# A change to a kernel

A Trainium2 kernel in raw Bass. Each change is traced through the code before it is run; then its result is given, and at the end why.

## The inputs

From the reference program:

~~~python
D_MODEL = 1024
BATCH = 1
SEQ = 512
DEPTH = 1
HEAD_DIM = 64
D_ATTN = D_MODEL // 2
D_RWKV = D_MODEL - D_ATTN
D_MIX = D_ATTN + D_RWKV
N_ATTN_HEADS = D_ATTN // HEAD_DIM
N_RWKV_HEADS = D_RWKV // HEAD_DIM
DILATED_BRANCHES = ((128, 1), (512, 4), (2048, 16))
Q_BLOCK = 128
LORA_DECAY = 32
LORA_AAA = 32
LORA_MV = 32
LORA_GATE = 96
D_FF = 4 * D_MODEL
NORM_EPS = 1e-6
GN_EPS = 64e-5
N_SHIFT = 3 * D_RWKV + LORA_DECAY + LORA_AAA + LORA_GATE
N_COLS_FIRST = 3 * D_ATTN + N_SHIFT
N_COLS_REST = N_COLS_FIRST + LORA_MV
N_ATTN_HEADS_2 = 8
ATTN_WIDTH = N_ATTN_HEADS_2 * HEAD_DIM
POOL_WIDTH = D_MODEL - ATTN_WIDTH
POOL_WINDOWS = (2, 4, 8, 16)
N_POOL_GROUPS = len(POOL_WINDOWS)
POOL_GROUP = POOL_WIDTH // N_POOL_GROUPS
IN_WIDTH = 3 * ATTN_WIDTH + POOL_WIDTH
MOBA_BLOCK = 256
MOBA_TOPK = 3
QUERY_CHUNK = 32
D_FF_2 = 4 * D_MODEL
EPS = 1e-6
_drawn_inputs = setup_inputs
def setup_inputs(seed=0):
    out = dict(first_inputs(seed))
    for name, value in second_inputs(seed + 1).items():
        if name != "x":
            out[name + "_2"] = value
    return out
def setup_inputs(seed=0):
    import zlib
    import numpy as np
    out = dict(_drawn_inputs(seed))
    spreads = {}
    factors = {'decay_up': 4.921,
     'aaa_a0': 3.62,
     'gn_w': 3.133,
     'gn_b': 8.0,
     'norm_mix_2': 7.107,
     'pool_scale_2': 21.851,
     'norm_mlp_2': 19.055,
     'norm_final_2': 7.401}
    for name, (base, spread) in spreads.items():
        noise = np.random.default_rng([zlib.crc32(name.encode()), seed]).standard_normal(out[name].shape)
        drawn = base * np.exp(spread * noise) if base else spread * noise
        out[name] = __import__('jax').numpy.asarray(drawn.astype(out[name].dtype))
    for name, factor in factors.items():
        out[name] = (out[name] * factor).astype(out[name].dtype)
    return out
~~~

## The kernel

This version passes the check below. Parts that the changes do not touch are left out, as marked.

~~~python
from contextlib import ExitStack
import numpy as np
import concourse.bass as bass
from concourse import mybir
F32 = mybir.dt.float32
F32R = mybir.dt.float32r
I32 = mybir.dt.int32
ALU = mybir.AluOpType
ACT = mybir.ActivationFunctionType
AX = mybir.AxisListType.X
P = 128
S = 512
TT = S // P
D = 1024
KT = D // P
# ... lines 16 to 24 left out
GW = 256
# ... lines 26 to 44 left out
def program(nc, a, out):
    with ExitStack() as ctx:
# ... lines 47 to 65 left out
        w_raw = sb("w_raw", [P, 2, KT, GW])
        w_hi = sb("w_hi", [P, 2, KT, GW], F32R)
        w_lo = sb("w_lo", [P, 2, KT, GW], F32R)
# ... lines 69 to 170 left out
        block_hi = w_hi[:, :, :, :].rearrange("q s k n -> q (s k n)")
        block_lo = w_lo[:, :, :, :].rearrange("q s k n -> q (s k n)")
# ... lines 173 to 186 left out
        names = (
            "consts_built", "page_loaded", "page_turned", "par_ready", "lora_loaded", "wpool_loaded",
            "gain_loaded", "part_squared", "pre_ready", "sd_ready", "x_rows_ready", "hn_ready", "rows_turned", "slot_free",
            "yg_ready", "hhi_ready",
            "hlo_ready", "w_hi_ready", "w_lo_ready", "mm_done", "tile_evacuated", "shifted", "squared", "square_f32",
# ... lines 192 to 200 left out
            "wb_hi", "wb_lo", "half_hi", "half_lo", "d_hi", "s_sum", "u_ready", "c_added", "a_ready", "t_sum", "t_pool", "t_hi", "t_lo",
            "out_ready", "stored",
        )
        sm = {n: sem(n) for n in names}
        w_in = [sem("w_in_even"), sem("w_in_odd")]
# ... lines 206 to 218 left out
        G_LORA, G_RKV, G_QK1, G_V1, G_OUT1, G_FFN1 = 0, 1, 7, 11, 13, 17
        T_LORA, T_RKV, T_QK1, T_V1, T_OUT1, T_FFN1 = 0, 2, 14, 22, 26, 34
        G_U2, G_IN2, G_OUT2, G_FFN2 = 49, 51, 57, 61
# ... lines 222 to 226 left out
        N_MIX1, N_FFN1, N_MIX2, N_FFN2 = range(4)
# ... lines 228 to 235 left out
        def group(b, q, u):
            return (G_FFN1, G_FFN2)[b] + 8 * q + u
# ... lines 238 to 254 left out
        def raw(g, part):
            k, j = ((0, 0), (1, 0), (0, 1), (1, 1))[part]
            return w_raw[:, g % 2, KH * k:KH * (k + 1), j * P:(j + 1) * P]
# ... lines 258 to 262 left out
        def rows(c):
            return slice(c * P, (c + 1) * P)
        def cols_of(g):
            return slice(g * GW, (g + 1) * GW)
        def landed(g):
            twice = (G_IN2 + n for n, (kind, p) in enumerate(IN2) if kind == "qk")
            return 16 * (g // 2 + 1 + sum(t <= g and t % 2 == g % 2 for t in twice))
# ... lines 270 to 281 left out
        def _(sp):
            def load(g, src, i=None, per=0, n=GW):
                if not (i is None and g < 2):
                    sp.wait_ge(sm["w_lo_ready"], at(g - 1, i, per))
                sp.dma_start(w_raw[:, g % 2, :, 0:n], src.rearrange("(k p) n -> p k n", p=P))\
                    .then_inc(w_in[g % 2], 16)
# ... lines 288 to 353 left out
            for c in range(2):
                load(G_U2 + c, w2[:, 1536 + c * GW:1536 + (c + 1) * GW])
            for n, (kind, p) in enumerate(IN2):
# ... lines 357 to 359 left out
                else:
                    sp.wait_ge(sm["w_lo_ready"], g - 1)
                    for k in range(2):
                        columns = slice(k * 512 + p * P, k * 512 + (p + 1) * P)
                        sp.dma_start(w_raw[:, g % 2, :, k * P:(k + 1) * P], w2[:, columns].rearrange("(k q) n -> q k n", q=P))\
                            .then_inc(w_in[g % 2], 16)
            for n in range(4):
                g, half, columns = G_OUT2 + n, (n + 1) % 2, slice(n // 2 * 512, n // 2 * 512 + 512)
                sp.wait_ge(sm["w_lo_ready"], g - 1)
                sp.dma_start(wide(w_raw, g), a["w_out_2"][0][half * 512:(half + 1) * 512, columns].rearrange("(k q) n -> q k n", q=P))\
                    .then_inc(w_in[g % 2], 16)
# ... lines 371 to 378 left out
        def _(pe):
            mm = nc.tensor.matmul
            def product(g, tile, banks, hb, hi, lo, first=True, last=True, i=None, per=0, tper=0, between=None,
                        lower=None):
                pe.wait_ge(sm["w_lo_ready"], at(g + 1, i, per))
                for j in range(2):
# ... lines 385 to 387 left out
                    for k in range(KT):
                        if lower is not None and j == 0:
                            pe.wait_ge(sm["hlo_ready"], lower + k + 1)
                        whi = w_hi[:, g % 2, k, j * P:(j + 1) * P]
                        wlo = w_lo[:, g % 2, k, j * P:(j + 1) * P]
                        mm(o, whi, hi[:, hb + k, :], start=first and k == 0, stop=False)
                        mm(o, whi, lo[:, hb + k, :], start=False, stop=False)
                        m = mm(o, wlo, hi[:, hb + k, :], start=False, stop=last and k == KT - 1)
# ... lines 396 to 404 left out
            def product_natural(g, tile):
                for c in range(2):
                    pe.wait_ge(sm["w_lo_ready"], g + c + 1)
                    for b in range(2):
                        t = tile + 2 * c + b
                        pe.wait_ge(sm["tile_evacuated"], t - 3)
                        for q in range(2):
                            o = ps[:, t % 4, q * GW:(q + 1) * GW]
                            tok = slice((2 * b + q) * P, (2 * b + q + 1) * P)
                            for k in range(KT):
                                whi, wlo = w_hi[:, (g + c) % 2, k, :], w_lo[:, (g + c) % 2, k, :]
# ... lines 416 to 419 left out
            def row_product(o, tok, g, hb, hi, lo, first, last, own=True, ks=range(KT)):
                for k in ks:
                    whi, wlo = w_hi[:, g % 2, k, :], w_lo[:, g % 2, k, :]
                    mm(o, hi[:, hb + k, tok], whi, start=first and own and k == ks[0], stop=False, skip_group_check=True)
                    mm(o, hi[:, hb + k, tok], wlo, start=False, stop=False, skip_group_check=True)
                    m = mm(o, lo[:, hb + k, tok], whi, start=False, stop=last and k == ks[-1], skip_group_check=True)
                return m
            def natural_group(g, tile, hb, hi, lo, first=True, last=True, i=None, per=0, tper=0):
                pe.wait_ge(sm["w_lo_ready"], at(g + 1, i, per))
                for b in range(2):
                    if first:
                        pe.wait_ge(sm["tile_evacuated"], at(tile + b - 3, i, tper))
                    for q in range(2):
                        m = row_product(ps[:, (tile + b) % 4, q * GW:(q + 1) * GW], rows(2 * b + q), g, hb, hi, lo, first, last,
                                        own=q == 0)
                    m.then_inc(sm["mm_done"], 1)
            def turn_rows(n, c):
                pe.wait_ge(sm["hn_ready"], 4 * n + c + 1)
                if c > 1:
                    pe.wait_ge(sm["hlo_ready"], H_NORM[n] + 2 * c - 2)
                for k in range(KT):
                    m = nc.tensor.transpose(ps[:, 4 + 2 * (c % 2) + k // 4, k % 4 * P:(k % 4 + 1) * P],
                                            hn[c % 2][:, k * P:(k + 1) * P], ident[:, :])
                    if k % 4 == 3:
                        m.then_inc(sm["rows_turned"], 1)
            def last_pair(n, g, tile, part):
                for c, late in ((0, 0), (1, 0), (0, 1), (1, 1), (2, 0), (3, 0), (2, 1), (3, 1)):
                    if c == 0:
                        pe.wait_ge(sm["w_lo_ready"], g + late + 1)
                    if not late:
                        pe.wait_ge(sm["tile_evacuated"], tile + c - 3)
                    m = part(c, late)
                    if late:
                        m.then_inc(sm["mm_done"], 1)
                    elif c == 3:
                        m.then_inc(sm["slot_free"], 1)
                    if n is not None and (c, late) == (3, 0):
                        turn_rows(n, 0)
                    if n is not None and (c, late) == (2, 1):
                        turn_rows(n, 1)
            def half_tokens(n, o, w, half):
                for k in range(KT):
                    if k % 4 == 0:
                        pe.wait_ge(sm["hlo_ready"], H_NORM[n] + 4 * half + 3 + k // 4)
                    tok = slice(2 * half * P, 2 * (half + 1) * P)
                    whi, wlo = w(w_hi, k), w(w_lo, k)
                    mm(o[:, tok], whi, h_hi[:, k, tok], start=k == 0, stop=False)
                    mm(o[:, tok], whi, h_lo[:, k, tok], start=False, stop=False)
                    m = mm(o[:, tok], wlo, h_hi[:, k, tok], start=False, stop=k == KT - 1)
                return m
            def first_tiles(n, g, tile):
                for half in range(2):
                    for c in range(2):
                        for j in range(2):
                            t = tile + 2 * c + j
                            if half == 0:
                                if j:
                                    pe.wait_ge(sm["w_lo_ready"], g + c + 1)
                                else:
                                    pe.wait_ge(sm["half_lo"], 2 * n + c - 1)
                                pe.wait_ge(sm["tile_evacuated"], t - 3)
# ... lines 481 to 489 stand in the diff
                g, tile, n = group(b, q, u), tile_at(b, q, u), seventh(b, q, u)
                low, high = slice(0, 2 * P), slice(2 * P, 4 * P)
                rhs = ((h_hi[:, 0:KH, low], h_lo[:, 0:KH, low]), (h_hi[:, KH:KT, low], h_lo[:, KH:KT, low]),
                       (th[:, 1, :, :], tl[:, 1, :, :]), (th[:, 0, :, :], tl[:, 0, :, :]), (th[:, 2, :, :], tl[:, 2, :, :]),
                       (h_hi[:, KH:KT, high], h_lo[:, KH:KT, high]), (th[:, 3, :, :], tl[:, 3, :, :]))
                def one(x, r, begin):
                    hi, lo = rhs[x]
                    o = region(b, q, u, r)
                    for k in range(KH):
                        whi, wlo = blocks(block_hi, u, x)[:, k, :], blocks(block_lo, u, x)[:, k, :]
                        mm(o, whi, hi[:, k, :], start=begin and k == 0, stop=False, skip_group_check=True)
                        mm(o, whi, lo[:, k, :], start=False, stop=False, skip_group_check=True)
                        m = mm(o, wlo, hi[:, k, :], start=False, stop=k == KH - 1, skip_group_check=True)
                    m.then_inc(sm["mm_done"], 1)
                pe.wait_ge(sm["tile_evacuated"], tile - 3)
                pe.wait_ge(sm["wb_lo"], block_at(b, q, u, A11))
                one(A11, 0, True)
                if u == 0:
                    pe.wait_ge(sm["tile_evacuated"], tile - 2)
                one(A12, 1, True)
                pe.wait_ge(sm["wb_lo"], block_at(b, q, u, SUM2))
                if (q, u) == (1, 0):
                    pe.wait_ge(sm["t_lo"], 4 * b + 4)
                pe.wait_ge(sm["u_ready"], 3 * n + 1)
                one(SUM2, 0, False)
                pe.wait_ge(sm["wb_lo"], block_at(b, q, u, SUM1))
                if u == 0:
                    pe.wait_ge(sm["tile_evacuated"], tile - 1)
                one(SUM1, 2, True)
                pe.wait_ge(sm["w_lo_ready"], g + 1)
                pe.wait_ge(sm["u_ready"], 3 * n + 2)
                one(SUM3, 0, False)
                pe.wait_ge(sm["wb_lo"], block_at(b, q, u, SUM4))
                if u == 0:
                    pe.wait_ge(sm["tile_evacuated"], tile)
                one(SUM4, 3, True)
                pe.wait_ge(sm["wb_lo"], block_at(b, q, u, A22))
                pe.wait_ge(sm["u_ready"], 3 * n + 3)
                one(A22, 0, False)
            def ffn(b, n, after_norm):
                for q in range(4):
                    if q == 0:
                        first_tiles(n, group(b, 0, 0), tile_at(b, 0, 0))
                        for u in (2, 3):
                            t = tile_at(b, 0, u)
                            product(group(b, 0, u), t, [(t + j) % 4 for j in range(2)], 0, h_hi, h_lo)
                    for u in seven(q):
                        seven_products(b, q, u)
                    g, tile, squares = group(b, q, 4), tile_at(b, q, 4), 4 + square_at(b, q, 0)
                    pe.wait_ge(sm["w_lo_ready"], g + 1)
                    for ks in (range(0, 6), range(6, 8)):
                        pe.wait_ge(sm["squared"], squares + ks[-1] + 1)
                        for c in range(TT):
                            if c % 2 == 0 and ks[0] == 0:
                                pe.wait_ge(sm["tile_evacuated"], tile + c // 2 - 3)
# ... lines 545 to 560 left out
            pe.wait_ge(sm["w_lo_ready"], 1)
# ... lines 562 to 573 left out
            def lora(p):
# ... lines 575 to 579 left out
                c = slice(p * P, (p + 1) * P)
                for m in range(2):
                    low = slice(32 * m, 32 * m + 32)
# ... lines 583 to 604 left out
            def tok(i, c):
                return slice(i * P + c * CH, i * P + (c + 1) * CH)
            half = (slice(0, CH), slice(CH, P))
# ... lines 608 to 778 left out
            def out_part(u, k0, k1):
                g, b = G_OUT1 + u // 2, u % 2
                pe.wait_ge(sm["w_lo_ready"], g + 1)
# ... lines 782 to 908 left out
            def channels(n, base):
                g, tile = G_IN2 + n, T_IN2 + 2 * n
                pe.wait_ge(sm["w_lo_ready"], g + 1)
                for j in range(2):
                    pe.wait_ge(sm["tile_evacuated"], tile + j - 3)
                    o = ps[:, (tile + j) % 4, :]
                    for k in range(KT):
                        whi, wlo = (w[:, g % 2, k, j * P:(j + 1) * P] for w in (w_hi, w_lo))
# ... lines 917 to 923 left out
            def tokens(n, base):
                g, tile = G_IN2 + n, T_IN2 + 2 * n
                pe.wait_ge(sm["w_lo_ready"], g + 1)
# ... lines 927 to 936 left out
            def mixed_step(o, c, g, hi, lo, k, first, last):
                whi, wlo = wide(w_hi, g)[:, k, :], wide(w_lo, g)[:, k, :]
                mm(o, hi[:, k, rows(c)], whi, start=first, stop=False)
                mm(o, hi[:, k, rows(c)], wlo, start=False, stop=False)
                return mm(o, lo[:, k, rows(c)], whi, start=False, stop=last)
# ... lines 942 to 947 left out
            def in_and_attention():
# ... lines 949 to 958 left out
                pe.wait_ge(sm["w_lo_ready"], g + 1)
# ... lines 960 to 962 left out
                    for k in range(HP):
                        m = mixed_step(ps[:, (T_OUT2 + c) % 4, :], c, g, m_hi, m_lo, k, k == 0, False)
                        if c % 2 and k == HP - 1:
                            m.then_inc(sm["mm_done"], 1)
                        if k % 2:
                            tick(32 + 2 * c + k // 2)
                g += 1
                pe.wait_ge(sm["w_lo_ready"], g + 1)
                for k in range(HP):
                    pe.wait_ge(sm["hlo_ready"], H_OUT2 + HP + k + 1)
                    for c in range(TT):
                        m = mixed_step(ps[:, (T_OUT2 + c) % 4, :], c, g, h_hi, h_lo, k, False, k == HP - 1)
                        if c % 2 and k == HP - 1:
                            m.then_inc(sm["mm_done"], 1)
                        if c % 2:
                            tick(40 + 2 * k + c // 2)
            for j in range(4):
                out_part(j, HP, KT)
            out_pair(N_FFN1, G_OUT1 + 2, T_OUT1 + 4)
            ffn(0, N_FFN1, N_MIX2)
            first_tiles(N_MIX2, G_U2, T_U2)
            in_and_attention()
            last_pair(N_FFN2, G_OUT2 + 2, T_OUT2 + 4, mixed_rows)
            ffn(1, N_FFN2, None)
        @blk.scalar
        def _(act):
            af = nc.scalar.activation
            def split(g, i=None, per=0, n=GW):
                act.wait_ge(w_in[g % 2], at(landed(g), i, 8 * per))
                if not (i is None and g < 2):
                    act.wait_ge(sm["mm_done"], at(done(g - 1), i, 2 * per))
                af(w_hi[:, g % 2, :, 0:n], w_raw[:, g % 2, :, 0:n], ACT.Copy).then_inc(sm["w_hi_ready"], 1)
            def evacuate(g, j, tile, dst, i=None, per=0, func=ACT.Copy, scale=1.0, bank=None):
                act.wait_ge(sm["mm_done"], at(done(g) + j + 1, i, 2 * per))
                af(dst, ps[:, tile % 4 if bank is None else bank, :], func, scale=scale).then_inc(sm["tile_evacuated"], 1)
            def part(src, c, g):
                act.drain()
                af(hn[c % 2][:, 0:src.shape[-1]], src, ACT.Square, accum_out=ssq[:, c, g:g + 1]).then_inc(sm["part_squared"], 1)
            def root(c):
                act.drain()
                if c == 0:
                    roots[0] += 1
                    act.wait_ge(sm["pre_ready"], roots[0])
                af(sd[:, c:c + 1], ssq[:, c, 3:4], ACT.Sqrt, bias=pre[:, c:c + 1], scale=1.0 / D).then_inc(sm["sd_ready"], 1)
            def second_root(n, c):
                act.wait_ge(sm["x_rows_ready"], 4 * (n - 1) + c + 1)
                af(hn[c % 2], xn[:, c, :], ACT.Square, accum_out=ssq[:, c, 0:1])
                act.drain()
                af(sd[:, TT + c:TT + c + 1], ssq[:, c, 0:1], ACT.Sqrt, bias=eps[:, 0:1], scale=1.0 / D).then_inc(sm["sd_ready"], 1)
            def upper(n, c):
                for b in range(2):
                    act.wait_ge(sm["rows_turned"], 8 * n + 2 * c + b + 1)
                    af(h_hi[:, 4 * b:4 * b + 4, rows(c)], by_k(ps[:, 4 + 2 * (c % 2) + b, :]), ACT.Copy).then_inc(sm["hhi_ready"], 1)
            roots = [0]
            def split_half(g, j):
# ... lines 1018 to 1028 stand in the diff
                if twice:
                    second_root(n, 0)
                last(1)
# ... lines 1032 to 1052 stand in the diff
                act.wait_ge(sm["mm_done"], block_free(b, q, u, n + count - 1))
                return af(blocks(block_hi, u, n, count), src, ACT.Copy)
            def upper_a(b, q, u):
                g = group(b, q, u)
                act.wait_ge(w_in[g % 2], landed(g))
                block_upper(b, q, u, A11, w_raw[:, g % 2, :, 0:P], 2).then_inc(sm["wb_hi"], 1)
            def upper_sum(b, q, u, n):
                act.wait_ge(sm["s_sum"], 4 * seventh(b, q, u) + {SUM1: 1, SUM2: 2, SUM3: 3, SUM4: 4}[n])
                src = {SUM1: S1, SUM2: S2, SUM3: raw(group(b, q, u), 2), SUM4: S4}[n]
                block_upper(b, q, u, n, src).then_inc(sm["w_hi_ready" if n == SUM3 else "wb_hi"], 1)
            def upper_a22(b, q, u):
                g = group(b, q, u)
                act.wait_ge(w_in[g % 2], landed(g))
                block_upper(b, q, u, A22, raw(g, 3)).then_inc(sm["wb_hi"], 1)
            def copied(b, q, u, step):
                at_, (product, j, n) = square_at(b, q, u), ((A11, 0, 0), (SUM2, 0, 1), (SUM3, 1, 1))[step]
                act.wait_ge(sm["mm_done"], done(group(b, q, u)) + product + 1)
                act.wait_ge(sm["squared"], at_ + j + 1)
                af(half_slot(b, q, u, j, n), region(b, q, u, 0), ACT.Copy).then_inc(sm["u_ready"], 1)
            def rest(b, q, u):
                act.wait_ge(sm["mm_done"], done(group(b, q, u)) + A22 + 1)
                af(half_slot(b, q, u, 1, 0), region(b, q, u, 0), ACT.Relu)
            def positive(b, q, u, j):
                if j == 0:
                    act.wait_ge(sm["c_added"], 4 * seventh(b, q, u) + 4)
                    o = tmp[:, 2 * (u % 2), :]
                else:
                    o = half_slot(b, q, u, 1, 1)
                af(o, o, ACT.Relu).then_inc(sm["tile_evacuated"], 1)
            def square_high(u, j):
                act.drain()
                af(a_hi[:, 2 * u + j, :], tmp[:, 2 * (u % 2) + j, :], ACT.Square).then_inc(sm["a_ready"], 1)
            def first_up(b, u, j):
                act.wait_ge(sm["squared"], square_at(b, 0, u) + j + 1)
                evacuate(group(b, 0, u), j, tile_at(b, 0, u) + j, tmp[:, 2 * (u % 2) + j, :], func=ACT.Relu)
            def upper_t(b, n):
                src, count = ((tf1[:, 1], 3), (tf1[:, 0], 2), (tf2[:, 0], 1), (tf2[:, 1], 2))[n]
                if n < 2:
                    act.wait_ge(sm["t_sum"], 3 * b + count)
                else:
                    act.wait_ge(sm["t_pool"], 2 * b + count)
                af(th[:, (1, 0, 2, 3)[n]], src, ACT.Copy).then_inc(sm["t_hi"], 1)
            def down_upper(g, half):
                act.wait_ge(w_in[g % 2], landed(g))
                act.wait_ge(sm["mm_done"], done(g - 1) + 2 * half + 2)
                k = slice(KH * half, KH * (half + 1))
                m = af(w_hi[:, g % 2, k, :], w_raw[:, g % 2, k, :], ACT.Copy)
                m.then_inc(sm["w_hi_ready" if half else "d_hi"], 1)
            def up(b, q, u):
                if u == 0:
                    upper_a22(b, q, u)
                    upper_sum(b, q, u, SUM3)
                else:
                    rest(b, q, u - 1)
                    if u < 3:
                        upper_a22(b, q, u + 1)
# ... lines 1109 to 1282 left out
            def carried(i, b):
                act.wait_ge(sm["f_done"], i + 1)
                for e in range(2):
                    q = slice(64 * e, 64 * e + 64)
# ... lines 1287 to 1442 left out
                act.wait_ge(sm["mm_done"], 2 * G_OUT1 + 4 + c + 1)
                part(ps[:, (T_OUT1 + 4 + c) % 4, :], c, 3)
            norm_pair(N_FFN1, G_FFN1, last_out1, True)
            tile = ffn(0)
            def last_down1(c):
                act.wait_ge(sm["tile_evacuated"], tile + c + 1)
                part(tbuf[:, c % 2, :], c, 3)
            norm_pair(N_MIX2, G_U2, last_down1, True)
            for c in range(2):
                if c:
                    split(G_U2 + c + 1)
                for j in range(2):
                    evacuate(G_U2 + c, j, T_U2 + 2 * c + j, uT[:, 2 * c + j, :])
            in_and_attention()
            act.wait_ge(sm["tile_evacuated"], T_OUT2 + 4)
            split(G_OUT2 + 3)
            for c in range(TT):
                part(xn[:, c, 0:2 * GW], c, 0)
            def last_out2(c):
                act.wait_ge(sm["tile_evacuated"], T_OUT2 + 4 + c + 1)
                part(xn[:, c, 2 * GW:4 * GW], c, 3)
            norm_pair(N_FFN2, G_FFN2, last_out2, False)
            tile = ffn(1)
            for c in range(TT):
                act.wait_ge(sm["tile_evacuated"], tile + c + 1)
                part(xn[:, c, 2 * GW:4 * GW], c, 3)
                root(c)
        @blk.vector
        def _(dve):
            v = nc.vector
            def split(g, i=None, per=0, n=GW):
                dve.wait_ge(sm["w_hi_ready"], at(g + 1, i, per))
                v.tensor_tensor(w_lo[:, g % 2, :, 0:n], w_raw[:, g % 2, :, 0:n], w_hi[:, g % 2, :, 0:n].bitcast(F32),
                                ALU.subtract).then_inc(sm["w_lo_ready"], 1)
            def lower(h, k, src):
                dve.wait_ge(sm["hhi_ready"], h + k + 1)
                v.tensor_tensor(h_lo[:, k, :], src, h_hi[:, k, :].bitcast(F32), ALU.subtract).then_inc(sm["hlo_ready"], 1)
            def inverse(at_, count):
                dve.wait_ge(sm["sd_ready"], count)
                v.reciprocal(sd[:, at_:at_ + 1], sd[:, at_:at_ + 1])
                dve.drain()
            def scaled_rows(c, at_, dst):
                return v.scalar_tensor_tensor(out=dst, in0=xn[:, c, :], scalar=sd[:, at_:at_ + 1], in1=gpre,
                                              op0=ALU.mult, op1=ALU.mult)
            def lower_rows(n, c):
                for b in range(2):
                    dve.wait_ge(sm["hhi_ready"], H_NORM[n] + 2 * c + b + 1)
                    v.tensor_tensor(h_lo[:, 4 * b:4 * b + 4, rows(c)], by_k(ps[:, 4 + 2 * (c % 2) + b, :]),
                                    h_hi[:, 4 * b:4 * b + 4, rows(c)].bitcast(F32), ALU.subtract).then_inc(sm["hlo_ready"], 1)
            H_NORM = (H_MIX1, H_FFN1, H_MIX2, H_FFN2)
            def sums_ready(count, parts):
                dve.wait_ge(sm["part_squared"], count)
                v.tensor_reduce(pre[:, :], ssq[:, :, 0:parts], AX, ALU.add)
                dve.drain()
                v.tensor_scalar(pre[:, :], pre[:, :], 1.0 / D, RMS_EPS, ALU.mult, ALU.add).then_inc(sm["pre_ready"], 1)
            def lower_half(n, c, g):
# ... lines 1499 to 1504 stand in the diff
                    v.scalar_tensor_tensor(out=xn[:, c, :], in0=yw[:, c, :], scalar=sd[:, c:c + 1], in1=xn[:, c, :],
                                           op0=ALU.mult, op1=ALU.add).then_inc(sm["x_rows_ready"], 1)
                def normed(c, count):
                    inverse(TT + c, sums + count)
                    scaled_rows(c, TT + c, hn[c % 2]).then_inc(sm["hn_ready"], 1)
                last(0)
                residual(0, 1)
                normed(0, 2)
                last(1)
                residual(1, 3)
                normed(1, 4)
                lower_half(n, 0, g)
# ... lines 1517 to 1528 stand in the diff
                def normed(c):
                    inverse(c, sums + c + 1)
                    scaled_rows(c, c, hn[c % 2]).then_inc(sm["hn_ready"], 1)
                last(0)
                normed(0)
                last(1)
                normed(1)
                lower_half(n, 0, g)
# ... lines 1537 to 1546 stand in the diff
                return v.tensor_tensor(blocks(block_lo, u, n, count), src, blocks(block_hi, u, n, count).bitcast(F32), ALU.subtract)
            def lower_block(b, q, u, n):
                g = group(b, q, u)
                src = {A11: w_raw[:, g % 2, :, 0:P], SUM1: S1, SUM2: S2, SUM3: raw(g, 2), SUM4: S4, A22: raw(g, 3)}[n]
                if n == SUM3:
                    dve.wait_ge(sm["w_hi_ready"], g + 1)
                    block_lower(u, n, src).then_inc(sm["w_lo_ready"], 1)
                else:
                    dve.wait_ge(sm["wb_hi"], block_at(b, q, u, n))
                    block_lower(u, n, src, 2 if n == A11 else 1).then_inc(sm["wb_lo"], 1)
            def down_lower(b, q, half):
                g = group(b, q, 4)
                if half:
                    dve.wait_ge(sm["w_hi_ready"], g + 1)
                else:
                    dve.wait_ge(sm["d_hi"], 3 * b + q)
                k = slice(KH * half, KH * (half + 1))
                m = v.tensor_tensor(w_lo[:, g % 2, k, :], w_raw[:, g % 2, k, :], w_hi[:, g % 2, k, :].bitcast(F32), ALU.subtract)
                if half:
                    m.then_inc(sm["w_lo_ready"], 1)
            def added(b, q, u, step):
                n, j, half, r = ((A12, 0, 0, 1), (SUM1, 0, 1, 2), (SUM3, 1, 1, 2), (SUM4, 0, 1, 3))[step]
                dve.wait_ge(sm["mm_done"], done(group(b, q, u)) + n + 1)
                if step < 3:
                    dve.wait_ge(sm["u_ready"], 3 * seventh(b, q, u) + step + 1)
                else:
                    dve.drain()
                o = half_slot(b, q, u, j, half)
                v.tensor_tensor(o, o, region(b, q, u, r), ALU.add).then_inc(sm["c_added"], 1)
            def square_low(b, q, u, j):
                at_ = square_at(b, q, u) + j
                dve.wait_ge(sm["a_ready"], at_ + 1)
                dve.wait_ge(sm["square_f32"], at_ + 1)
                v.tensor_tensor(a_lo[:, 2 * u + j, :], hsq[:, j, :], a_hi[:, 2 * u + j, :].bitcast(F32), ALU.subtract)\
                    .then_inc(sm["squared"], 1)
            def sums_t():
                def banks(k):
                    return [(slice(c * P, (c + 1) * P), by_k(ps[:, 4 + 2 * c + k, :])) for c in range(2)]
                for tok, o in banks(1):
                    m = v.tensor_tensor(tf2[:, 0, :, tok], o, h_hi[:, 0:KH, 2 * P + tok.start:2 * P + tok.stop].bitcast(F32),
                                        ALU.subtract)
                m.then_inc(sm["t_sum"], 1)
                for tok, o in banks(0):
                    v.tensor_tensor(tf1[:, 0, :, tok], o, h_hi[:, 0:KH, tok].bitcast(F32), ALU.subtract)
                dve.drain()
                v.tensor_tensor(tf1[:, 0], tf1[:, 0], h_lo[:, 0:KH, 0:2 * P].bitcast(F32), ALU.subtract).then_inc(sm["t_sum"], 1)
                dve.drain()
                for tok, o in banks(1):
                    m = v.tensor_tensor(tf1[:, 1, :, tok], o, tf1[:, 0, :, tok], ALU.subtract)
                m.then_inc(sm["t_sum"], 1)
            def lower_t(b, n):
                src, at_ = ((tf1[:, 1], 1), (tf1[:, 0], 0), (tf2[:, 0], 2), (tf2[:, 1], 3))[n]
                dve.wait_ge(sm["t_hi"], 4 * b + n + 1)
                v.tensor_tensor(tl[:, at_], src, th[:, at_].bitcast(F32), ALU.subtract).then_inc(sm["t_lo"], 1)
            def up(b, q, u):
                if u == 0:
# ... lines 1603 to 1632 left out
            def add_rows(dst, tile, g, j, columns):
                dve.wait_ge(sm["mm_done"], done(g) + j + 1)
                o = dst[:, 2 * j:2 * j + 2, columns]
# ... lines 1636 to 1710 left out
            def shift(slot, dst, mu):
                v.tensor_tensor(hn_odd[:, slot * S:(slot + 1) * S], zraw[:, slot, 0:S], zraw[:, slot, 1:S + 1], ALU.subtract)
# ... lines 1713 to 1881 left out
            for i in range(NB):
                for l in range(nl):
# ... lines 1884 to 1890 left out
                    if l < nl - 1:
                        t = Tm[:, :, :].rearrange("q (e p) t -> q e (p t)", e=2)
                        v.tensor_tensor(t, t, dt, ALU.subtract).then_inc(sm["t_ready"], 1)
# ... lines 1894 to 1896 left out
                    else:
                        r = Rm[i % 2][:, :, :].rearrange("q (e p) t -> q e (p t)", e=2)
                        v.tensor_tensor(r, r, dt, ALU.subtract).then_inc(sm["r_final"], 1)
# ... lines 1900 to 1931 left out
            def lower_mix(p, src):
                dve.wait_ge(sm["hhi_ready"], H_OUT2 + HP + p + 1)
                v.tensor_tensor(h_lo[:, p, :], src, h_hi[:, p, :].bitcast(F32), ALU.subtract).then_inc(sm["hlo_ready"], 1)
# ... lines 1935 to 1945 left out
            def window(g):
# ... lines 1947 to 1955 left out
                v.scalar_tensor_tensor(out=uT[:, g, 16:S], in0=total[:, 16:S], scalar=2.0 ** -(g + 1), in1=uT[:, g, 16:S],
                                       op0=ALU.mult, op1=ALU.subtract)
                dve.drain()
                v.tensor_tensor(uT[:, g, 0:16], early[:, :], uT[:, g, 0:16], ALU.subtract).then_inc(sm["window_ready"], 1)
# ... lines 1960 to 1979 left out
            norm_twice(N_FFN1, G_FFN1, S_FFN1, last_out1)
            g, tile = ffn(0)
            def last_down1(c):
# ... lines 1983 to 1988 left out
                columns = slice(2 * GW, 4 * GW)
                v.tensor_tensor(tbuf[:, c % 2, :], yw[:, c, columns], ps[:, (tile + c) % 4, :], ALU.add)\
                    .then_inc(sm["tile_evacuated"], 1)
                dve.drain()
                v.tensor_tensor(yw[:, c, columns], tbuf[:, c % 2, :], gpost[:, columns], ALU.mult)
            norm_twice(N_MIX2, G_U2, S_MIX2, last_down1)
            split(G_U2 + 2)
# ... lines 1996 to 2005 left out
            for g in range(4):
                dve.wait_ge(sm["hhi_ready"], H_OUT2 + g + 1)
                v.scalar_tensor_tensor(out=m_lo[:, g, :], in0=ps[:, 6 + g % 2, :], scalar=cols("pool_scale_2", g),
                                       in1=m_hi[:, g, :].bitcast(F32), op0=ALU.mult, op1=ALU.subtract).then_inc(sm["hlo_ready"], 1)
# ... lines 2010 to 2027 left out
            norm_once(N_FFN2, G_FFN2, S_FFN2, last_out2)
# ... lines 2029 to 2037 left out
        def _(pool):
# ... lines 2039 to 2085 left out
            for l in range(len(LEVELS), 0, -1):
                g_.tensor_tensor(big_mask[:, l, :], big_mask[:, l, :], big_mask[:, l - 1, :], ALU.subtract)
                pool.drain()
            g_.tensor_tensor(big_mask[:, 0, :], big_mask[:, 0, :], ident[:, :], ALU.subtract)
            pool.drain()
            for c in range(2):
                q = slice(c * CH, (c + 1) * CH)
# ... lines 2093 to 2097 left out
            for p in range(HP):
                pool.wait_ge(sm["cum_ready"], p + 1)
                g_.tensor_tensor(lx, tmp[:, 3, :], kap[:, p, :], ALU.subtract).then_inc(sm["lx_ready"], 1)
# ... lines 2101 to 2123 left out
            def first_inverse(i):
# ... lines 2125 to 2129 left out
                g_.tensor_tensor(Rm[i % 2][:, :, :], spread(identc[:, :]), Rm[i % 2][:, :, :], ALU.subtract).then_inc(sm["r0_ready"], 1)
# ... lines 2131 to 2135 left out
            def root(i):
                pool.wait_ge(sm["var_ready"], i + 1)
                g_.tensor_tensor(yrs[:, :], var[:, :], mhalf[:, :], ALU.pow).then_inc(sm["yrs_ready"], 1)
# ... lines 2139 to 2152 left out
            for i in range(NB):
# ... lines 2154 to 2162 left out
                if i:
                    root(i - 1)
                if i + 1 < NB:
                    level(i + 1, 0)
                    level(i + 1, 1)
            shifted_output(NB - 2)
            shifted_output(NB - 1)
            pool.drain()
            def sums_s(b, q, u):
                g, n = group(b, q, u), seventh(b, q, u)
                pool.wait_ge(w_in[g % 2], landed(g))
                if n:
                    pool.wait_ge(sm["wb_lo"], block_at(*before(b, q, u), SUM1))
                g_.tensor_tensor(S1, raw(g, 2), raw(g, 3), ALU.add).then_inc(sm["s_sum"], 1)
                pool.drain()
                g_.tensor_tensor(S2, S1, raw(g, 0), ALU.subtract).then_inc(sm["s_sum"], 1)
                g_.tensor_tensor(raw(g, 2), raw(g, 0), raw(g, 2), ALU.subtract).then_inc(sm["s_sum"], 1)
            def last_sum(b, q, u):
                g, n = group(b, q, u), seventh(b, q, u)
                if n:
                    pool.wait_ge(sm["wb_lo"], block_at(*before(b, q, u), SUM4))
                pool.drain()
                g_.tensor_tensor(S4, raw(g, 1), S2, ALU.subtract).then_inc(sm["s_sum"], 1)
            def before(b, q, u):
                if u:
                    return b, q, u - 1
                return (b, q - 1, 3) if q > 1 else (b - 1, 3, 3)
            def square_f32(b, q, u, j):
                pool.wait_ge(sm["tile_evacuated"], tile_at(b, q, u) + j + 1)
                pool.wait_ge(sm["squared"], square_at(b, q, u) + j + 3)
                x = tmp[:, 2 * (u % 2) + j, :]
                g_.tensor_tensor(hsq[:, j, :], x, x, ALU.mult).then_inc(sm["square_f32"], 1)
            def ffn(b, n):
                pool.wait_ge(sm["t_sum"], 3 * b + 1)
                t3, t4 = tf2[:, 0], tf2[:, 1]
                g_.tensor_tensor(t3, t3, h_lo[:, 0:KH, 2 * P:4 * P].bitcast(F32), ALU.subtract).then_inc(sm["t_pool"], 1)
                square_f32(b, 0, 0, 0)
                pool.wait_ge(sm["t_sum"], 3 * b + 3)
                g_.tensor_tensor(t4, h_hi[:, KH:KT, 0:2 * P].bitcast(F32), tf1[:, 1], ALU.subtract)
                pool.drain()
                g_.tensor_tensor(t4, t4, h_lo[:, KH:KT, 0:2 * P].bitcast(F32), ALU.add).then_inc(sm["t_pool"], 1)
                square_f32(b, 0, 0, 1)
                for u in range(1, 4):
                    square_f32(b, 0, u, 0)
                    square_f32(b, 0, u, 1)
                for q in range(1, 4):
                    sums_s(b, q, 0)
                    last_sum(b, q, 0)
                    sums_s(b, q, 1)
                    for u in range(4):
                        if u < 3:
                            last_sum(b, q, u + 1)
                        if u:
                            square_f32(b, q, u - 1, 0)
                            square_f32(b, q, u - 1, 1)
                        if u < 2:
# ... lines 2219 to 2233 stand in the diff
                    if j + u == 0:
                        pool.wait_ge(sm["gain_loaded"], 80)
# ... lines 2236 to 2242 stand in the diff
            pool.drain()
            for g in range(4):
                g_.tensor_copy(rcnt[:, g, :], early[:, :].bitcast(I32))
            pool.drain()
            for g in range(4):
                m = g_.tensor_scalar(rcnt[:, g, :], rcnt[:, g, :], float(2 ** (g + 1)), None, ALU.min)
            m.then_inc(sm["consts_built"], 1)
# ... lines 2250 to 2256 stand in the diff
        "w_ffn_down", "norm_mix_2", "w_in_2", "w_pool_2", "pool_scale_2", "w_out_2", "norm_mlp_2", "w_up_2", "w_down_2",
        "norm_final_2")
def kernel(**inputs):
    import concourse.bacc as bacc
    from concourse.bass_utils import run_bass_kernel_spmd
    nc = bacc.Bacc("TRN2", target_bir_lowering=False, num_devices=1)
    arrays, handles = {}, {}
    for name in _INS:
        array = np.ascontiguousarray(inputs[name])
        arrays[name + "_dram"] = array
        handles[name] = nc.dram_tensor(name + "_dram", array.shape, mybir.dt.from_np(array.dtype), kind="ExternalInput").ap()
    out = nc.dram_tensor("out_dram", (1, S, D), F32, kind="ExternalOutput").ap()
    program(nc, handles, out)
    return run_bass_kernel_spmd(nc, [arrays], core_ids=[0]).results[0]["out_dram"]
~~~

## The check

Each version is built for the chip and then run in the instruction-level simulator with its race detector on. The run must end, and the outputs must be finite and agree with the reference within bounds. A version can fail by a data race, a semaphore race, a deadlock, NaN or inf, wrong values, a read of memory that it has not written, or a refusal by the build. The simulator fills memory that was never written with NaN and refuses most reads of bytes that still belong to an earlier tile. The race detector takes semaphore waits and drains, with what follows from them, as order. Queue order serves between TensorE's matmuls and transposes, except in the row-tile case below; on another engine it does not order a compute instruction's write after an earlier compute instruction's read, whatever the distance. It also counts as data races, when nothing orders them, two engines on one PSUM bank and 32-partition quadrant, reads included; two matmuls from different row tiles of one tiling mode into one bank and quadrant; and two Pool instructions in which different Q7 cores both read or both write the same 16 partitions, the cores being counted from each operand's start partition. A wait on an engine's compute instruction covers its earlier compute instructions. Most reads of SBUF or PSUM bytes last written under another tensor's name are refused, padding included.

## Change 1, to the kernel above

~~~diff
--- before.py
+++ after.py
@@ -481,9 +481,8 @@
                             m = half_tokens(n, ps[:, t % 4, :], lambda x, k: x[:, (g + c) % 2, k, j * P:(j + 1) * P], half)
                             if half == 1:
                                 m.then_inc(sm["mm_done"], 1)
-                            if half == 0 and (c, j) == (0, 1):
+                            if half == 0 and (c, j) == (1, 0):
                                 turn_rows(n, 2)
-                            if half == 0 and (c, j) == (1, 0):
                                 turn_rows(n, 3)
             H_NORM = (H_MIX1, H_FFN1, H_MIX2, H_FFN2)
             def seven_products(b, q, u):
@@ -1018,11 +1017,6 @@
                 columns = slice(j * P, (j + 1) * P)
                 af(w_hi[:, g % 2, :, columns], w_raw[:, g % 2, :, columns], ACT.Copy)\
                     .then_inc(sm["w_hi_ready" if j else "half_hi"], 1)
-            def split_freed(n, g):
-                act.wait_ge(w_in[g % 2], landed(g))
-                act.wait_ge(sm["slot_free"], n)
-                split_half(g, 0)
-                split_half(g, 1)
             def norm_pair(n, g, last, twice):
                 last(0)
                 root(0)
@@ -1032,21 +1026,23 @@
                 root(1)
                 if twice:
                     second_root(n, 1)
-                split_freed(n, g)
+                act.wait_ge(w_in[g % 2], landed(g))
+                act.wait_ge(sm["slot_free"], n)
+                split_half(g, 0)
+                split_half(g, 1)
                 upper(n, 0)
                 upper(n, 1)
                 last(2)
                 root(2)
+                last(3)
+                root(3)
                 act.wait_ge(w_in[(g + 1) % 2], landed(g + 1))
                 act.wait_ge(sm["mm_done"], done(g))
                 split_half(g + 1, 0)
-                last(3)
-                root(3)
                 if twice:
                     second_root(n, 2)
+                    second_root(n, 3)
                 split_half(g + 1, 1)
-                if twice:
-                    second_root(n, 3)
                 upper(n, 2)
                 upper(n, 3)
             def block_upper(b, q, u, n, src, count=1):
@@ -1499,6 +1495,11 @@
                 dve.wait_ge(sm["half_hi"], 2 * n + c - 1)
                 v.tensor_tensor(w_lo[:, g % 2, :, 0:P], w_raw[:, g % 2, :, 0:P], w_hi[:, g % 2, :, 0:P].bitcast(F32),
                                 ALU.subtract).then_inc(sm["half_lo"], 1)
+            def lower_rest(g):
+                dve.wait_ge(sm["w_hi_ready"], g + 1)
+                columns = slice(P, 2 * P)
+                v.tensor_tensor(w_lo[:, g % 2, :, columns], w_raw[:, g % 2, :, columns], w_hi[:, g % 2, :, columns].bitcast(F32),
+                                ALU.subtract).then_inc(sm["w_lo_ready"], 1)
             def norm_twice(n, g, sums, last):
                 def residual(c, count):
                     inverse(c, sums + count)
@@ -1517,12 +1518,13 @@
                 lower_rows(n, 0)
                 lower_rows(n, 1)
                 last(2)
+                last(3)
                 residual(2, 5)
                 lower_half(n, 1, g + 1)
-                last(3)
+                residual(3, 6)
                 normed(2, 7)
-                residual(3, 6)
                 normed(3, 8)
+                lower_rest(g + 1)
                 lower_rows(n, 2)
                 lower_rows(n, 3)
             def norm_once(n, g, sums, last):
@@ -1537,10 +1539,11 @@
                 lower_rows(n, 0)
                 lower_rows(n, 1)
                 last(2)
+                last(3)
                 normed(2)
                 lower_half(n, 1, g + 1)
-                last(3)
                 normed(3)
+                lower_rest(g + 1)
                 lower_rows(n, 2)
                 lower_rows(n, 3)
             def block_lower(u, n, src, count=1):
@@ -2219,15 +2222,14 @@
                             sums_s(b, q, u + 2)
                     square_f32(b, q, 3, 0)
                     square_f32(b, q, 3, 1)
-            def other_halves(n, g):
-                for c in range(2):
-                    pool.wait_ge(sm["w_hi_ready"], g + c + 1)
-                    pool.wait_ge(sm["half_lo"], 2 * n + c - 1)
-                    columns = slice(P, 2 * P)
-                    g_.tensor_tensor(w_lo[:, (g + c) % 2, :, columns], w_raw[:, (g + c) % 2, :, columns],
-                                     w_hi[:, (g + c) % 2, :, columns].bitcast(F32), ALU.subtract).then_inc(sm["w_lo_ready"], 1)
+            def other_half(n, g):
+                pool.wait_ge(sm["w_hi_ready"], g + 1)
+                pool.wait_ge(sm["half_lo"], 2 * n - 1)
+                columns = slice(P, 2 * P)
+                g_.tensor_tensor(w_lo[:, g % 2, :, columns], w_raw[:, g % 2, :, columns],
+                                 w_hi[:, g % 2, :, columns].bitcast(F32), ALU.subtract).then_inc(sm["w_lo_ready"], 1)
             pool.nop().then_inc(sm["squared"], 4)
-            other_halves(N_FFN1, G_FFN1)
+            other_half(N_FFN1, G_FFN1)
             ffn(0, N_FFN1)
             for j in range(2):
                 for u in range(2):
@@ -2236,7 +2238,7 @@
                     pool.wait_ge(sm["part_squared"], Q_MIX2 + 4 * j + 2 * u + 2)
                     o = yw[:, 2 * u:2 * u + 2, cols_of(j)]
                     g_.tensor_tensor(o, o, gpost[:, cols_of(j)].unsqueeze(1).broadcast_to([P, 2, GW]), ALU.mult).then_inc(sm["yg_ready"], 1)
-            other_halves(N_MIX2, G_U2)
+            other_half(N_MIX2, G_U2)
             pool.wait_ge(sm["tile_evacuated"], T_U2 + 1)
             pool.dma_start(wpool[:, :, :], a["w_pool_2"][0].rearrange("g c d -> c g d")).then_inc(sm["wpool_loaded"], 16)
             g_.iota(early[:, :].bitcast(I32), pattern=[[1, 16]], base=1, channel_multiplier=0)
@@ -2250,7 +2252,7 @@
             for h in range(H):
                 m = g_.tensor_scalar(bias[:, h, :], delta[:, :], float(2.0 ** (-8.0 * (h + 1) / H)), None, ALU.mult)
             m.then_inc(sm["bias_built"], 1)
-            other_halves(N_FFN2, G_FFN2)
+            other_half(N_FFN2, G_FFN2)
             ffn(1, N_FFN2)
 _INS = ("x", "norm_mix_pre", "norm_mix_post", "norm_ffn_pre", "norm_ffn_post", "w_in_first", "mu_shift", "attn_out_gain",
         "decay_w0", "decay_up", "aaa_a0", "aaa_up", "gate_up", "k_k", "k_a", "r_k", "gn_w", "gn_b", "w_out", "w_ffn_up",
~~~

### Trace

1. The hunks, in order.
- PE `first_tiles`: `turn_rows(n, 2)` moves from after (half 0, c 0, j 1) to after (half 0, c 1, j 0), next to `turn_rows(n, 3)`. It touches `hn`, PSUM banks 4 to 7 and `rows_turned`.
- ACT `split_freed` is inlined into `norm_pair`, keeping both its waits.
- ACT `norm_pair`: `last(3)`, `root(3)` move ahead of `split_half(g + 1, 0)`, and `second_root(n, 3)` ahead of `split_half(g + 1, 1)`. It touches `hn`, `ssq`, `sd`, `sd_ready`, `half_hi`, `w_hi_ready`.
- DVE gains `lower_rest(g)`, which writes the second 128 columns of `w_lo` and increments `w_lo_ready`.
- DVE `norm_twice` and `norm_once`: `last(3)` moves earlier, `residual(3, 6)` goes ahead of `normed(2, 7)`, and `lower_rest(g + 1)` is added before `lower_rows(n, 2)`.
- Pool: `other_halves` (groups g and g+1) becomes `other_half` (group g only), at three call sites.

2. Does the moved transpose close a cycle? PE at (1, 0) waits `half_lo` >= 2n and `tile_evacuated` >= tile - 1. DVE supplies `half_lo` 2n in `lower_half(n, 1, g + 1)`, which needs `half_hi` 2n. ACT gives that after `last(3)`, `root(3)` and `mm_done >= done(g)`, all of which belong to the previous product. `last(3)` on DVE stands before `lower_half`, so the last tile has been taken. PE then does `turn_rows(n, 2)`: `hn_ready` 4n+3 and `hlo_ready` H_NORM+2, given by `normed(2)` and `lower_rows(n, 0)`. For row 3 the values are 4n+4 and H_NORM+4, from `normed(3)` and `lower_rows(n, 1)`. None of these needs the turns themselves.

3. Can (1, 1) be reached? It waits `w_lo_ready` >= g+2. `lower_rest(g + 1)` waits `w_hi_ready` >= g+2, from ACT's `split_half(g + 1, 1)`, which stands before `upper(n, 2)`. ACT's `second_root(n, 3)` needs `x_rows_ready` 4(n-1)+4, from `residual(3, 6)`, now ahead of the normed rows. No cycle appears in the printed lines.

4. Do the `sd_ready` counts still agree? ACT's order is root 2, root 3, second root 2, second root 3: sums+5, 6, 7, 8. DVE waits 5 and 6 in the residuals, then 7 and 8 in `normed`. For `norm_once`, the waits are sums+3 and sums+4 against root 2 and root 3. Both agree.

5. Are `hn` writes covered? ACT's `part(…, 3)` can write `hn[1]` after `upper(n, 1)`, which waits on the `rows_turned` of row 1, so the transpose has read it. `second_root(n, 2)` writes `hn[0]`, and DVE's `normed(2, 7)` overwrites it only after `sd_ready` 7, an increment of a later ACT instruction. `normed(3, 8)` does the same with `hn[1]` and 8. In `norm_once`, `normed(2)` writes `hn[0]` after root 2's increment while ACT's part for row 3 writes `hn[1]`: different buffers.

6. Is `lower_rest` legal and are its bytes written? It reads `w_raw` and `w_hi` columns 128 to 255 in SBUF. `w_hi_ready` g+2 follows ACT's write of those columns, and ACT waited `landed(g + 1)` before splitting. All operands are SBUF on VectorE, and the shape equals that of `lower_half`. This closes.

7. Who increments `w_lo_ready`, and in what order? Take n = N_FFN1 = 1, g = G_FFN1 = 17. Before the change both increments, to 18 and to 19, came from Pool in one sequence. Now 18 is meant to come from Pool's `other_half(1, 17)`, and 19 from DVE's `lower_rest(18)`. Pool waits `w_hi_ready` >= 18 and `half_lo` >= 1. DVE waits `w_hi_ready` >= 19. The semaphore is a plain counter: whichever comes first makes it 18.

8. Does anything make DVE's increment follow Pool's? DVE's wait on `w_hi_ready` 19 leads to ACT's `split_half(18, 1)`. Ahead of it on ACT stand `landed(18)`, `mm_done >= done(17)`, `x_rows_ready` and `sd_ready` producers. `done(17)` is the count through group 16: `evacuate` waits `done(g) + j + 1` for group g's own tiles, so `done(g)` is the total before group g. That is `last_pair`, which PE finishes before its `w_lo_ready` >= 18 wait in `first_tiles`. So this chain does not pass through Pool's group 17 half.

9. Could the turned rows supply the order? PE does wait `w_lo_ready` >= 18 at (0, 1) before `turn_rows(n, 2)`, and DVE's `lower_rows(n, 2)` follows those turns through `rows_turned` and `hhi_ready`. But `lower_rest(g + 1)` is placed before `lower_rows(n, 2)`. The earlier `lower_rows(n, 0)` and `(n, 1)` depend on turns inside `last_pair`, also ahead of that wait.

10. Could a Pool result serve instead? Pool's preceding items, such as `pool.nop().then_inc(sm["squared"], 4)` and the `yg_ready` products, come before `other_half`, so waiting on them says nothing of it. `half_lo` runs from DVE to Pool, the wrong direction. No printed DVE wait between `lower_half(n, 0, g)` and `lower_rest(g + 1)` names an increment behind `other_half`. The bodies of the `last_*` callbacks are partly left out; those seen take the previous product's tiles.

11. What does the lost order mean? PE's wait for 18 can be met by DVE's increment for group 18 while Pool still writes `w_lo[:, 1, :, 128:256]` of group 17. SP's load for group 19 waits `w_lo_ready` >= g-1 = 18 if it has the usual form, and could then refill `w_raw` slot 1 under Pool's read. The engines are independent processors that synchronize only through semaphores, as the Trainium skill's architecture page says, so Pool's likely head start is timing and not order. The same holds at g = 49 and g = 61.

12. Weighing: deadlock, buffers, counts and operands close. The split of one counter's consecutive increments between Pool and DVE does not. The wait for g+1 can be met by different increments at all three norms, regardless of the simulated timing. A data race on `w_lo` would be its consequence, but the fault lies in the semaphore itself. The forecast is a semaphore race on `w_lo_ready`, first at G_FFN1.

Verdict before the run: it fails with a semaphore race (chance of passing: 9 in 100).

### Result

The version failed with a semaphore race.

~~~text
SemaphoreRace: DVE (I-13811) increments semaphore 118:w_lo_ready from 18 to 19 and is not ordered after SP (I-137)'s wait for it >= 18, which can be met by Pool (I-15505) (incremented it to 18) and also by this update: on hardware the wait may pass after either.
~~~

## Trying a fix

Steps 7, 8 and 11 found this fault: DVE (I-13811), `lower_rest(18)`, takes `w_lo_ready` from 18 to 19, unordered after SP (I-137)'s wait for 18 or Pool (I-15505)'s increment to 18. DVE needs to wait for Pool's increment; the shared helper covers all three norms.

~~~diff
--- before.py
+++ after.py
@@ -1497,4 +1497,5 @@
                                 ALU.subtract).then_inc(sm["half_lo"], 1)
             def lower_rest(g):
+                dve.wait_ge(sm["w_lo_ready"], g)
                 dve.wait_ge(sm["w_hi_ready"], g + 1)
                 columns = slice(P, 2 * P)
~~~

The helper receives g + 1, so DVE waits for 18, 50 and 62, each supplied by Pool's `other_half`. Its increment then follows the one that SP counted. Pool needs only the first `lower_half` and ACT's first split, both earlier, so no cycle appears. Counts and space stay unchanged. The remaining risk is a second fault behind the first, likely in the partly unprinted `last` callbacks, whose order the change moved. Chance of passing: 83 in 100.

The patched version passed the check.

The run confirms the cure: DVE now follows Pool at all three norms. No chip ran it. It gives up DVE's freedom to start the second half's subtraction before Pool ends its own; no printed place needs the same mend. "Pool needs only the first `lower_half` and ACT's first split" holds for `other_half` alone: the `yg_ready` products ahead of it in Pool's queue at `N_MIX2` also wait for `gain_loaded` and `part_squared`.

## Why change 1 failed

For a wait for at least a count, an increment that it did not count is safe when ordered after the wait, or after the increments that it counted; the race message reflects this rule. Before the change Pool's program order in `other_halves` supplied that order.

On hardware, SP could refill `w_raw` slot 1 under Pool's read, and PE could read unfinished `w_lo`.

The trace in hindsight. The forecast before the run of change 1 was right, by the right cause; steps 7 to 9 decided it. Step 10 is inexact for group 17: the printed `yg_ready` products come before `other_half(N_MIX2, G_U2)` but after `other_half(N_FFN1, G_FFN1)`. No printed DVE wait ahead of `lower_rest(g + 1)` names them, so its conclusion stands. Step 11 rested on a guess, "if it has the usual form"; the message settles that SP has a wait for 18. Step 10 left the hidden bodies of the `last_*` callbacks open; the result shows that they supply no order at `G_FFN1`. Step 8 inferred `done` from its use, as its definition is left out. The pass of the patched version settles in the simulator the doubts in steps 2 to 6. The failing run named the fault at `G_FFN1` alone; at 49 and 61 it rests on the code.

To carry over. When successive increments of one counting semaphore are divided between two engines, check that the later increment is ordered after the earlier one, or after every wait for the earlier count. A direct wait by the later producer is one way, and a chain through other waits serves as well. Without either order, a wait for the earlier value can be met by the wrong producer.
